# A change to a kernel

A Trainium2 kernel in raw Bass. Each change is traced through the code before it is run; then its result is given, and at the end why.

## The inputs

From the reference program:

~~~python
D_MODEL = 1024
BATCH = 1
SEQ = 256
DEPTH = 2
HEAD_DIM = 64
EPS = 1e-6
SWA_Q_HEADS = 8
SWA_KV_HEADS = 2
SWA_GROUP = SWA_Q_HEADS // SWA_KV_HEADS
WINDOW = 128
BLOCK = 128
SWA_WIDTH = SWA_Q_HEADS * HEAD_DIM
KV_WIDTH = SWA_KV_HEADS * HEAD_DIM
SSM_WIDTH = D_MODEL // 2
SSM_GROUP_CH = 16
SSM_GROUPS = SSM_WIDTH // SSM_GROUP_CH
SSM_STATE = 64
DT_MIN = 0.001
DT_MAX = 0.1
EVEN_IN = SWA_WIDTH + 2 * KV_WIDTH + SSM_WIDTH
EVEN_MIX = SWA_WIDTH + SSM_WIDTH
SB_HEADS = D_MODEL // HEAD_DIM
SB_WIDTH = SB_HEADS * HEAD_DIM
SB_BLOCK = 128
D_FF = -(-8 * D_MODEL // (3 * 256)) * 256
N_EVEN = (DEPTH + 1) // 2
N_ODD = DEPTH // 2
DEPTH_2 = 1
M_HEADS = 4
M_HEAD_DIM = 128
M_WIDTH = M_HEADS * M_HEAD_DIM
CONV_W = 4
CHUNK = 128
A_HEADS = 8
A_HEAD_DIM = 64
A_WIDTH = A_HEADS * A_HEAD_DIM
DIL_PATTERNS = ((128, 1), (512, 4), (2048, 16))
N_BUCKETS = 32
MAX_DISTANCE = 2048
MIX_WIDTH = M_WIDTH + A_WIDTH
IN_COLS = 3 * M_WIDTH + 2 * M_HEADS + 3 * A_WIDTH
PEER_HEADS = 8
def setup_inputs(seed=0):
    out = dict(first_inputs(seed))
    for name, value in second_inputs(seed + 1).items():
        if name != "x":
            out[name + "_2"] = value
    return out
def setup_inputs(seed=0):
    import zlib
    import numpy as np
    out = dict(_drawn_inputs(seed))
    spreads = {}
    factors = {'even_norm': 7.186,
     'q_norm': 8.0,
     'k_norm': 8.0,
     'sinks': 4.777,
     'ssm_a_re': 8.0,
     'ssm_b_re': 3.072,
     'ssm_b_im': 3.118,
     'ssm_c_re': 3.052,
     'ssm_c_im': 3.043,
     'ssm_b_glu': 8.0,
     'odd_norm': 4.078,
     'norm1_g_2': 4.67,
     'conv_b_2': 6.433,
     'ig_b_2': 200.0,
     'mh_norm_g_2': 8.0,
     'skip_m_2': 8.0,
     'qn_g_2': 8.0,
     'kn_g_2': 8.0,
     'norm2_g_2': 8.0,
     'w_query_2': 5.814,
     'sub_keys1_2': 5.986,
     'sub_keys2_2': 5.9,
     'expert_u_2': 6.449,
     'expert_v_2': 5.792}
    for name, (base, spread) in spreads.items():
        noise = np.random.default_rng([zlib.crc32(name.encode()), seed]).standard_normal(out[name].shape)
        drawn = base * np.exp(spread * noise) if base else spread * noise
        out[name] = __import__('jax').numpy.asarray(drawn.astype(out[name].dtype))
    for name, factor in factors.items():
        out[name] = (out[name] * factor).astype(out[name].dtype)
    return out
~~~

## The kernel

This version passes the check below. Parts that the changes do not touch are left out, as marked.

~~~python
from contextlib import ExitStack
import numpy as np
import concourse.bass as bass
from concourse import mybir
P = 128
D = 1024
T = 256
NT = T // P
KC = D // P
RING = 3
UNROLL = 2 * RING
FC = 2816 // P
HD = 64
SG = 16
NH = 8
MH = 4
PH = 8
# ... lines 18 to 34 left out
ROUND = 12582912.0
PI_LO = 3.1415925
STAGES = 6
NORMS = ["even_norm", "mlp0_norm", "odd_norm", "mlp1_norm", "mix_norm", "peer_norm"]
LASTS = [("even", "out", 7), ("mlp0", "down", FC - 1), ("odd", "out", 7), ("mlp1", "down", FC - 1),
         ("mix", "out", 3), ("peer", "v", NE1 - 1)]
STAGE_OF = {"mlp0": 1, "mlp1": 3}
EVEN_HEADS = [(n // 2, n % 2, 4, HD * (n % 2)) for n in range(NH)]
# ... lines 43 to 52 stand in the diff
        names.extend([(n, "gate", 0), (n, "up", 0)])
        for c in range(1, FC):
            names.extend([(n, "gate", c), (n, "up", c), (n, "down", c - 1)])
        names.append((n, "down", FC - 1))
    names += [("even", "u", j) for j in range(4)] + [("even", "k", 0)]
    names += [("even", "q", j) for j in range(4)] + [("even", "v", 0)]
    names += [("even", "out", j) for j in range(4)] + [("even", "glu", j) for j in range(2)]
    names += [("even", "out", j) for j in range(4, 8)]
# ... lines 61 to 74 left out
AT = {name: n for n, name in enumerate(STRIPS)}
NS = len(STRIPS)
CONST = {}
PARAM = {}
def _columns(table, widths):
    at = 0
    for name, width in widths:
        table[name] = (at, at + width)
# ... lines 83 to 91 stand in the diff
    ("log_dt", SG), ("ssm_d", 4), ("b_glu", 4), ("conv_w", 16), ("conv_b", 4), ("ig_b", 1),
    ("fg_b", 1), ("mh_norm", MH), ("skip", MH), ("qn", 4), ("kn", 4)])
def build(nc, A, out):
    with ExitStack() as ctx:
        def sb(name, shape, dt=F32):
            return ctx.enter_context(nc.sbuf_tensor(name, shape, dt))
        def sem(name):
            return ctx.enter_context(nc.semaphore(name))
# ... lines 100 to 105 left out
        hT_hi = sb("hT_hi", [P, KC, T], F32R)
        hT_lo = sb("hT_lo", [P, KC, T], F32R)
        a_hi = sb("a_hi", [P, 2, T], F32R)
        a_lo = sb("a_lo", [P, 2, T], F32R)
        const = sb("const", [P, N_CONST])
        param = sb("param", [P, N_PARAM])
# ... lines 112 to 119 left out
        def k(name, a=0, b=None):
            lo, hi = CONST[name]
            return const[:, lo + a:(hi if b is None else lo + b)]
        def prm(name, a=0, b=None):
            lo, hi = PARAM[name]
            return param[:, lo + a:(hi if b is None else lo + b)]
# ... lines 126 to 138 left out
        ident = k("ident")
        ones = k("ones")
# ... lines 141 to 150 left out
        e_sq = L(5, T)
# ... lines 152 to 163 left out
        e_y = L(4, T)
        e_mixT = L(KC, T)
# ... lines 166 to 176 left out
        o_mixT = L(KC, T)
# ... lines 178 to 206 left out
        m_mixT = L(KC, T)
# ... lines 208 to 240 left out
        mix_high = sem("mix_high")
# ... lines 242 to 272 left out
        y_high = sem("y_high")
        y_low = sem("y_low")
        glu_sig = sem("glu_sig")
        glu_out = sem("glu_out")
# ... lines 277 to 337 left out
        def half_tiles(eng, first, step, more=None):
            with eng.Fori(0, HALF // UNROLL) as i:
                for u in range(UNROLL):
                    step(first + u, i)
            for e in range(HALF // UNROLL * UNROLL, HALF if more is None else HALF + more):
                step(first + e, None)
        n_strips = AT[LASTS[STAGES - 1]] + 1
        def small_load(eng, name, dst, src):
            eng.dma_start(dst, src).then_inc(small_in[SMALL.index(name)], 16)
        def small_wait(eng, name):
            eng.wait_ge(small_in[SMALL.index(name)], 16 * SMALL_N[name])
        @block.sync
        def _(sp):
            for n in range(RING):
                sp.dma_start(ring[:, n, :], A["strips"][n]).then_inc(strip_landed[n], 16)
            rounds = n_strips // RING
            with sp.Fori(1, rounds) as i:
                for j in range(RING):
                    sp.wait_ge(low_ready, RING * i + (j + 1 - RING))
                    sp.dma_start(ring[:, j, :], A["strips"][RING * i + j]).then_inc(strip_landed[j], 16)
            for n in range(rounds * RING, n_strips):
                sp.wait_ge(low_ready, n + 1 - RING)
                sp.dma_start(ring[:, n % RING, :], A["strips"][n]).then_inc(strip_landed[n % RING], 16)
# ... lines 361 to 364 left out
        def _(pe):
            def split(n, i=None):
                pe.wait_ge(low_ready, n + 1 if i is None else UNROLL * i + (n + 1))
                return w_hi[:, n % RING, :], w_lo[:, n % RING, :]
# ... lines 369 to 375 left out
            def strip_fm(out, w, fresh=None):
                for c in range(KC):
                    input_ready(fresh, c)
                    cols = slice(c * P, (c + 1) * P)
                    mm = mm3(out, w[0][:, cols], w[1][:, cols], hT_hi[:, c, :], hT_lo[:, c, :],
                             c == 0, c == KC - 1)
# ... lines 382 to 389 left out
            def proj_fm(name, fresh=None):
                w = split(AT[name])
                strip_fm(ps[:, proj_bank(), 0:T], w, fresh)
            def proj_tm(name):
                w = split(AT[name])
                b = proj_bank()
                for a in range(NT):
                    for c in range(KC):
                        cols, tok = slice(c * P, (c + 1) * P), slice(a * P, (a + 1) * P)
                        mm = mm3(ps[:, b, tok], hT_hi[:, c, tok], hT_lo[:, c, tok], w[0][:, cols],
                                 w[1][:, cols], c == 0, c == KC - 1)
                mm.then_inc(strip_done, 1)
            def proj_tm_pair(name, g, fresh=None):
                b = proj_bank()
                for half in range(2):
                    w = split(AT[name + (2 * g + half,)])
                    for a in range(NT):
                        for c in range(4):
                            input_ready(fresh, 4 * half + c)
                            cols, tok = slice(c * T, (c + 1) * T), slice(a * P, (a + 1) * P)
                            mm = mm3(ps[:, b, a * T:(a + 1) * T], hT_hi[:, 4 * half + c, tok],
                                     hT_lo[:, 4 * half + c, tok], w[0][:, cols], w[1][:, cols],
# ... lines 412 to 414 left out
            def norm(i):
                for a in range(NT):
                    pe.wait_ge(diag_ready, NT * i + a + 1)
                    for c in range(KC):
# ... lines 419 to 421 left out
                        if a == NT - 1 and c % 2:
                            mm.then_inc(turned, 1)
            def rows(w, hi, lo, first, last):
                for a in range(NT):
                    for b in range(2):
                        tok, cols = slice(a * P, (a + 1) * P), slice(b * 512, (b + 1) * 512)
                        mm = mm3(ps[:, 2 * a + b, :], hi[:, tok], lo[:, tok], w[0][:, cols],
                                 w[1][:, cols], first, last, skip_group_check=True)
# ... lines 430 to 441 stand in the diff
                                   start=(c == 0), stop=(c == chunks - 1))
                mm.then_inc(sq_summed, 1)
            def head_spread(rows, table, chunks, bank):
                table = table.rearrange("p a b -> p (a b)")
                for n, c in enumerate(chunks):
                    mm = pe.matmul(ps[:, bank + n // 2, (n % 2) * T:(n % 2 + 1) * T],
                                   table[0:16, c * P:(c + 1) * P], rows[0:16, 0, :], start=True, stop=True)
# ... lines 449 to 460 left out
            def attention_out(t, heads, v, probs_s, pT):
                pe.wait_ge(probs, t + 1)
                for n in range(NH):
                    if n >= 4:
                        pe.wait_ge(pT_out, NH * t + n - 3)
                    for b in range(3):
                        mm = pe.transpose(ps[:, n % 4, b * P:(b + 1) * P],
                                          probs_s[:, n, b * P:(b + 1) * P], ident)
# ... lines 469 to 479 left out
                                   stop=True, skip_group_check=True)
                    if n % 2:
                        mm.then_inc(pv_done, 1)
            def even():
                for j in range(4):
                    proj_fm(("even", "u", j), None if j else 0)
                proj_fm(("even", "k", 0))
# ... lines 487 to 492 stand in the diff
                pe.wait_ge(rs_ready, 1)
                head_spread(e_rt, e_rt[:, 1:5, :], range(5), 1)
                def bu(c):
                    if c >= 2:
                        pe.wait_ge(bu_used, c - 1)
                    lo = 32 * (c % 4)
                    for part in range(2):
# ... lines 500 to 503 left out
                def y(c):
                    pe.wait_ge(back, c + 1)
                    if c == 0:
                        pe.wait_ge(cw_ready, 1)
                    lo = 32 * (c % 4)
                    for part in range(2):
                        mm = pe.matmul(ps[lo:lo + 32, 4 + (c // 4) % 2, 0:T], e_CW[:, part, c, :],
                                       e_h[:, c % 4, part, :], start=(part == 0),
                                       stop=(part == 1), skip_group_check=True)
                    mm.then_inc(y_done, 1)
                small_wait(pe, "ssm")
                bu(0)
                bu(1)
                attention(0, e_qk, EVEN_HEADS)
                for c in range(SG):
                    if c >= 4 and c % 4 == 0 and c >= 8:
# ... lines 520 to 534 stand in the diff
                    for j in range(2):
# ... lines 536 to 544 stand in the diff
                    for part in range(2):
                        strip_fm(ps[:, bank + 2 * part, 0:T], split(strip + part, i),
                                 None if part else fresh)
                def down(strip, c, i=None):
                    w = split(strip, i)
                    pe.wait_ge(ff_ready, FC * n + c + 1 if i is None else 2 * i + (FC * n + c + 1))
                    first = i is None and c == 0
                    rows(w, a_hi[:, c % 2, :], a_lo[:, c % 2, :], first, i is None and c == FC - 1)
# ... lines 553 to 564 left out
            def odd():
# ... lines 566 to 579 left out
                def cum(j):
                    pe.wait_ge(sp_masked, j + 1)
                    for h in (2 * j, 2 * j + 1):
                        pe.matmul(ps[:, h % 4, 0:3 * P], k("neg_tri"), o_sp[:, h % 4, :], start=False,
                                  stop=False, skip_group_check=True)
                        mm = pe.matmul(ps[:, h % 4, P:T], k("neg_ones"), o_sp[:, h % 4, T:3 * P],
# ... lines 586 to 609 left out
                out_rows(1, "odd", range(2))
                ov(7)
                out_rows(1, "odd", range(2, KC))
            def mix():
# ... lines 614 to 619 left out
                for n in range(3):
                    mm = pe.transpose(ps[:, 7, n * MH:(n + 1) * MH],
                                      m_row[0:MH, 7 if n == 2 else 3, (n % 2) * P:(n % 2 + 1) * P],
                                      ident[0:MH, 0:MH])
                mm.then_inc(cols_done, 1)
                small_wait(pe, "mix")
# ... lines 626 to 651 left out
                for h in range(MH):
                    pe.matmul(ps[:, h, :], k("head_row", h * P, (h + 1) * P)[0:MH],
# ... lines 654 to 664 left out
                for h in range(MH):
# ... lines 666 to 670 left out
                    for at, l0, l1 in ((0, vh[:, 0, :], vh[:, 1, :]), (T, ones, ones)):
# ... lines 672 to 678 left out
                out_rows(2, "mix", range(3), MIX_ORDER)
                pe.wait_ge(hm_sq, 1)
                for h in range(MH):
                    mm = pe.matmul(ps[0:MH, 4, 0:T], k("all_sel", MH * h, MH * h + MH), m_dn[:, h, :],
                                   start=(h == 0), stop=(h == MH - 1))
                mm.then_inc(hm_summed, 1)
                out_rows(2, "mix", [3], MIX_ORDER)
                pe.wait_ge(rs_ready, 3)
                for h in range(MH):
                    mm = pe.matmul(ps[:, 4 + h // 2, (h % 2) * T:(h % 2 + 1) * T],
                                   k("head_row", h * P, (h + 1) * P)[0:MH], m_row[0:MH, 9, :], start=True,
                                   stop=True)
                mm.then_inc(hm_wide, 1)
                out_rows(2, "mix", range(4, KC), MIX_ORDER)
            def peer():
                first = nproj[0]
                small_wait(pe, "keys")
                def key_scores(s):
                    pe.wait_ge(evac, first + s + 1)
# ... lines 698 to 712 left out
                def up(e, i=None):
                    w = split(base + e, i)
# ... lines 715 to 738 left out
                for n in range(3):
                    for a in range(NT):
                        mm = pe.transpose(ps[:, 6 + n // 2, (n % 2) * T + a * P:(n % 2) * T + (a + 1) * P],
                                          xn[:, 0, n * T + a * P:n * T + (a + 1) * P], ident)
# ... lines 743 to 747 left out
                for c in range(KC):
                    for a in range(NT):
                        pe.matmul(ps[:, c // 2, (c % 2) * T + a * P:(c % 2) * T + (a + 1) * P],
                                  x_s[:, a, c * P:(c + 1) * P], ident, start=(c % 2 == 0 and a == 0),
                                  stop=False, skip_group_check=True)
                base = AT[("peer", "v", 0)]
                def down(e, i=None):
                    w = split(base + e, i)
                    pe.wait_ge(ff_ready, 2 * FC + e + 1 if i is None else UNROLL * i + (2 * FC + e + 1))
                    for c in range(KC):
# ... lines 758 to 762 left out
                def down_and_gate(e, i):
                    down(e, i)
                    scatter(1, e, i)
                half_tiles(pe, 0, down_and_gate)
                half_tiles(pe, HALF, down)
                pe.wait_ge(yT_out, 2)
                for c in range(KC):
                    for a in range(NT):
# ... lines 771 to 777 stand in the diff
                norm(n)
                body()
# ... lines 780 to 787 stand in the diff
            ch = Chain(sc, act_chain)
            nproj = [0]
            split = [0]
            def high(n, i=None):
                sc.wait_ge(strip_landed[n % RING], 16 * (n // RING + 1) if i is None
                           else 32 * i + 16 * (n // RING + 1))
                if i is not None:
                    sc.wait_ge(strip_done, UNROLL * i + (n + 1 - RING))
                elif n >= RING:
                    sc.wait_ge(strip_done, n + 1 - RING)
                sc.activation(w_hi[:, n % RING, :], ring[:, n % RING, :], ACT.Copy).then_inc(high_ready, 1)
            def high_to(n):
# ... lines 800 to 812 stand in the diff
                high_to(first + (1 if i else RING - 1))
                for a in range(NT):
                    if i:
                        sc.wait_ge(x_ready, 4 * (i - 1) + 2 * (a + 1))
                    ch.link(sc.activation(xn[:, a, :], x_s[:, a, :], ACT.Square, accum_out=stat[:, a:a + 1]))
                    sc.activation(stat[:, 2 + a:3 + a], stat[:, a:a + 1], ACT.Sqrt, bias=k("eps"),
                                  scale=1.0 / D).then_inc(roots, 1)
                if i == 3:
                    small_load(sc, "mix", m_bias.rearrange("p a b -> p (a b)"), A["rel"])
                    small_load(sc, "mix", m_wqk.rearrange("p a b c -> p (a b c)"), A["wqk"])
                    small_load(sc, "mix", m_rt[0:16, 4:8, :].rearrange("p a b -> p (a b)"), A["head_rows"])
                if i == 5:
                    small_load(sc, "keys", keys_s.rearrange("p a b -> p (a b)"), A["keys"])
                for c in range(KC // 2):
                    sc.wait_ge(turned, 4 * i + c + 1)
                    for cc in range(2):
                        ins = sc.activation(hT_hi[:, 2 * c + cc, :], ps[:, norm_bank(i, c), cc * T:(cc + 1) * T],
                                            ACT.Copy, scale=prm(NORMS[i], 2 * c + cc, 2 * c + cc + 1))
                    ins.then_inc(hT_high, 1)
                high_to(first + RING - 1)
            def out_of(name, dst, src=None, func=ACT.Copy, width=T, **kw):
                high_to(AT[name] + RING - 1)
# ... lines 835 to 847 left out
            def attention_out(t, pT, mixT, at):
                for n in range(NH):
                    sc.wait_ge(pT_done, NH * t + n + 1)
                    sc.activation(pT[:, n, :], ps[:, n % 4, 0:3 * P], ACT.Copy).then_inc(pT_out, 1)
                for j in range(4):
                    sc.wait_ge(pv_done, 4 * t + j + 1)
                    sc.activation(mixT[:, at + j, :], ps[:, j % 2, 0:T], ACT.Copy).then_inc(pv_out, 1)
            def even():
# ... lines 856 to 861 left out
                for j in range(4):
                    out_of(("even", "u", j), e_uT[:, j, :])
                out_of(("even", "k", 0), e_qk[:, 4, :])
                for j in range(4):
                    out_of(("even", "q", j), e_qk[:, j, :])
                out_of(("even", "v", 0), e_v.rearrange("p a b -> p (a b)"))
                sc.wait_ge(sq_summed, 1)
                sc.activation(e_rt[0:16, 0, :], ps[0:16, 0, 0:T], ACT.Sqrt, bias=k("eps")[0:16],
                              scale=1.0 / HD).then_inc(rt_ready, 1)
# ... lines 871 to 877 stand in the diff
                    sc.activation(e_y[:, j, :], e_y[:, j, :], ACT.Gelu_apprx_tanh).then_inc(y_gelu, 1)
                    if j == 0:
# ... lines 880 to 893 stand in the diff
                def silu(strip, c, i=None):
                    sc.wait_ge(strip_done, strip + 1 if i is None else UNROLL * i + (strip + 1))
                    sc.activation(f_silu[:, c % 2, :], ps[:, 4 + c % 2, 0:T], ACT.Silu).then_inc(silu_ready, 1)
                silu(base, 0)
                high_to(base + 3)
                with sc.Fori(0, (FC - 2) // 2) as i:
                    for u in range(2):
                        at = base + 2 + 3 * u
# ... lines 902 to 905 left out
                split[0] = base + 2 + 3 * (FC - 2) + 2
                at = base + 2 + 3 * (FC - 2)
                high_to(at + 2)
                silu(at, FC - 1)
                high_to(at + 3)
            def odd():
# ... lines 912 to 926 left out
                def ov_copy(j):
                    sc.wait_ge(ov_done, j + 1)
                    sc.activation(o_mixT[:, j, :], ps[:, 6 + j % 2, 0:T], ACT.Copy).then_inc(ov_out, 1)
# ... lines 930 to 938 left out
                mix_split(1, o_mixT, range(6))
                weights(7)
                high_to(AT[("odd", "out", 1)])
# ... lines 942 to 944 left out
                mix_split(1, o_mixT, range(6, KC))
                high_to(AT[("odd", "out", 7)])
            def mix():
                r = m_row[0:MH]
                high_to(AT[("mix", "if", 0)] + RING - 1)
# ... lines 950 to 964 left out
                sc.activation(m_rc.rearrange("p a b -> p (a b)"), ps[:, 7, 0:3 * MH],
                              ACT.Copy).then_inc(cols_out, 1)
# ... lines 967 to 969 left out
                for h in range(MH):
                    sc.wait_ge(qkm_done, h + 1)
                    ch.add(sc.activation(m_qm[:, h, :], ps[:, h, 0:T], ACT.Copy))
                    sc.activation(m_km[:, h, :], ps[:, h, T:2 * T], ACT.Copy,
# ... lines 974 to 979 left out
                sc.activation(m_rt[0:16, 0, :], ps[0:16, 6, 0:T], ACT.Sqrt, bias=k("eps")[0:16],
# ... lines 981 to 1000 left out
                mix_split(2, m_mixT, MIX_ORDER[:4])
                high_to(AT[("mix", "out", MIX_ORDER[4])])
                sc.wait_ge(hm_summed, 1)
                sc.activation(r[:, 9, :], ps[0:MH, 4, 0:T], ACT.Sqrt, bias=k("eps")[0:MH],
                              scale=1.0 / P).then_inc(rt_ready, 1)
                high_to(AT[("mix", "out", MIX_ORDER[5])])
                sc.wait_ge(ym_ready, 1)
                mix_split(2, m_mixT, MIX_ORDER[4:])
                high_to(AT[("mix", "out", MIX_ORDER[7])])
            def peer():
                def key_copy(s):
                    sc.wait_ge(key_done, s + 1)
                    sc.activation(r_sc[:, s].rearrange("p a b -> p (a b)"), ps[:, 6 + s % 2, 0:T],
                                  ACT.Copy).then_inc(key_out, 1)
# ... lines 1015 to 1029 left out
                high_to(base + RING - 2)
# ... lines 1031 to 1047 left out
                def act_high(e, i=None):
                    src = act[:, e, :] if i is None else act[:, bass.ds(UNROLL * i + e, 1), :].rearrange(
                        "p a t -> p (a t)")
                    sc.activation(a_hi[:, e % 2, :], src, ACT.Copy).then_inc(a_high, 1)
# ... lines 1052 to 1061 left out
                sc.activation(xn[:, 1, :], ps[:, 2:4, :].rearrange("p a b -> p (a b)"),
                              ACT.Copy).then_inc(yT_out, 1)
            for n, body in enumerate([even, lambda: mlp(0, "mlp0"), odd, lambda: mlp(1, "mlp1"), mix,
                                      peer][:STAGES]):
                norm(n)
                body()
        @block.vector
        def _(ve):
            ch = Chain(ve, dve_chain)
            def tt(o, a, b, op):
                return ve.tensor_tensor(o, a, b, op)
            def low(n, i=None):
# ... lines 1074 to 1084 stand in the diff
                    for a in range(NT):
                        if a == 0:
                            ve.wait_ge(first_half, i)
                        else:
                            ve.wait_ge(strip_done, AT[LASTS[i - 1]] + 1)
                        for b in range(2):
                            v = x_s[:, a, b * 512:(b + 1) * 512]
# ... lines 1092 to 1098 stand in the diff
                    ch.link(ve.reciprocal(stat[:, 4 + a:5 + a], stat[:, 2 + a:3 + a]))
                    ve.tensor_scalar(scale_diag[:, a, :], ident, stat[:, 4 + a:5 + a], None,
                                     ALU.mult).then_inc(diag_ready, 1)
                for c in range(KC // 2):
                    ve.wait_ge(hT_high, 4 * i + c + 1)
                    for cc in range(2):
                        j = 2 * c + cc
                        ins = ve.scalar_tensor_tensor(out=hT_lo[:, j, :], in0=ps[:, norm_bank(i, c), cc * T:(cc + 1) * T],
                                                      scalar=prm(NORMS[i], j, j + 1),
                                                      in1=hT_hi[:, j, :].bitcast(F32), op0=ALU.mult,
# ... lines 1109 to 1112 left out
            def invert(n, rows):
                ve.wait_ge(rt_ready, n)
                ve.reciprocal(rows, rows).then_inc(rs_ready, 1)
# ... lines 1116 to 1145 left out
            def softmax_out(t, S, sm, count, sink):
# ... lines 1147 to 1151 left out
                    ch.add(ve.tensor_reduce(sm[:, 1, at:at + NH], s, AX, ALU.add))
                ch.wait()
                if sink:
                    ch.link(tt(sm[:, 1, :], sm[:, 1, :], sm[:, 2, :], ALU.add))
                ch.link(ve.reciprocal(sm[:, 3, :], sm[:, 1, :]))
                for s, at, w in parts:
                    ins = tt(s, s, bc(sm[:, 3, at:at + NH], 2, [P, NH, w]), ALU.mult)
                    if at == 0:
# ... lines 1160 to 1165 stand in the diff
                ch.add(tt(p(2), prm("a_im"), p(0), ALU.mult))
                tt(p(1), prm("a_re"), p(0), ALU.mult).then_inc(prm_dve, 1)
                ve.wait_ge(prm_dve, 1)
                ch.link(ve.tensor_scalar(p(4), p(2), INV_2PI, None, ALU.mult))
                ch.link(ve.tensor_scalar(p(4), p(4), ROUND, None, ALU.add))
                ch.link(ve.tensor_scalar(p(4), p(4), -ROUND, None, ALU.add))
                ch.link(ve.scalar_tensor_tensor(out=p(5), in0=p(4), scalar=-C1, in1=p(2), op0=ALU.mult, op1=ALU.add))
                ch.link(ve.scalar_tensor_tensor(out=p(5), in0=p(4), scalar=-C2, in1=p(5), op0=ALU.mult, op1=ALU.add))
# ... lines 1174 to 1208 left out
                while n < T:
                    if n == P:
                        ve.wait_ge(evac, 9)
                        tt(e_sq, e_qk, e_qk, ALU.mult).then_inc(sq_ready, 1)
# ... lines 1213 to 1232 left out
                def ssm(c):
# ... lines 1234 to 1248 left out
                def y(j):
                    ve.wait_ge(y_done, 4 * j + 4)
                    ve.scalar_tensor_tensor(out=e_y[:, j, :], in0=e_uT[:, j, :], scalar=prm("ssm_d", j, j + 1),
                                            in1=ps[:, 4 + j % 2, 0:T], op0=ALU.mult,
                                            op1=ALU.add).then_inc(y_sum, 1)
                ssm(0)
                ssm(1)
                mask = k("window_mask")
                softmax_in(0, e_S, e_sm, lambda n: (mask[:, 0:P], mask[:, P:3 * P]), prm("sinks"))
                for c in range(2, 6):
                    ssm(c)
                softmax_out(0, e_S, e_sm, None, True)
                for c in range(6, SG):
                    ssm(c)
# ... lines 1263 to 1269 stand in the diff
                y(2)
# ... lines 1271 to 1281 stand in the diff
                    at = lambda v: v if i is None else 2 * i + v
                    ve.wait_ge(strip_done, strip + 1 if i is None else UNROLL * i + (strip + 1))
                    ve.wait_ge(silu_ready, at(FC * n + c + 1))
                    tt(f_act[:, c % 2, :], f_silu[:, c % 2, :], ps[:, 6 + c % 2, 0:T],
                       ALU.mult).then_inc(a_ready, 1)
                    ve.wait_ge(a_ready, at(FC * n + c + 1))
                    ve.tensor_copy(a_hi[:, c % 2, :], f_act[:, c % 2, :]).then_inc(a_high, 1)
                    ve.wait_ge(a_high, at(FC * n + c + 1))
# ... lines 1290 to 1306 left out
            def odd():
# ... lines 1308 to 1326 left out
                mix_split(1, o_mixT)
            def mix():
# ... lines 1329 to 1359 left out
                small_wait(ve, "mix")
# ... lines 1361 to 1373 left out
                softmax_out(1, m_S, m_sm, k("dilated_count"), False)
# ... lines 1375 to 1381 left out
                mix_split(2, m_mixT, range(4), MIX_ORDER)
# ... lines 1383 to 1396 left out
                mix_split(2, m_mixT, range(4, KC), MIX_ORDER)
# ... lines 1398 to 1401 left out
            def peer():
# ... lines 1403 to 1434 left out
                iota16 = k("iota", 0, TOPK).unsqueeze(1).unsqueeze(1).broadcast_to(big)
                for a in range(NT):
                    for part in range(2):
                        at = r_hlf[:, part, a * P:(a + 1) * P].rearrange("p (h k) -> p h k", h=PH)
                        keys = r_if[:, a, part:2 * PH:2, :]
                        ch.link(tt(tmp, at.unsqueeze(3).broadcast_to(big), iota16, ALU.is_equal))
                        ch.link(tt(tmp, tmp, keys.unsqueeze(2).broadcast_to(big), ALU.mult))
# ... lines 1442 to 1451 left out
                ch.add(ve.tensor_copy(iota_b[:, :], k("iota")))
# ... lines 1453 to 1510 left out
            for n, body in enumerate([even, lambda: mlp(0, "mlp0"), odd, lambda: mlp(1, "mlp1"), mix,
# ... lines 1512 to 1520 left out
        def _(po):
# ... lines 1522 to 1526 left out
            def lows(first, last):
                for n in range(AT[first], AT[last] + 1):
                    low(n)
            lows(STRIPS[0], ("even", "v", 0))
# ... lines 1531 to 1543 left out
            po.wait_ge(low_ready, AT[("even", "out", 4)])
            lows(("even", "out", 4), ("even", "out", 7))
# ... lines 1546 to 1576 left out
def _constants():
# ... lines 1578 to 1581 left out
    put("ident", np.eye(P))
    put("ones", np.ones((P, P)))
    put("head_sel", (j % 16 == 2 * (j // 16) + i // HD) * 1.0)
    put("all_sel", np.tile(np.eye(MH).reshape(1, -1), (P, 1)))
    put("neg_tri", (i >= j) * -1.0)
    put("neg_ones", -np.ones((P, P)))
    put("iota", np.broadcast_to(j, (P, P)))
# ... lines 1589 to 1596 left out
    put("dilated_count", count)
    put("dilated_mask", np.where(count > 0, 0.0, -BIG))
    put("head_row", np.repeat(np.eye(MH), P, axis=1))
    put("eps", np.full((P, 1), EPS))
# ... lines 1601 to 1606 left out
def _layout(v):
    f = {n: np.asarray(a) for n, a in v.items()}
    strips = np.empty((NS, P, D), np.float32)
    def cols(w, at, rows=D):
        w = w[:, at]
        return w.reshape(rows // P, P, w.shape[1]).transpose(1, 0, 2).reshape(P, -1)
# ... lines 1613 to 1616 left out
    for j in range(4):
        put(("even", "u", j), cols(w, 768 + P * j + ar(P)))
        put(("even", "q", j), cols(w, np.concatenate([HD * j + ar(HD), HD * (j + 4) + ar(HD)])))
    put(("even", "k", 0), cols(w, 512 + ar(P)))
    put(("even", "v", 0), cols(w, 640 + ar(P)))
    for j in range(2):
        put(("even", "glu", j), cols(f["ssm_w_glu"][0], 256 * j + ar(256), 512))
    w = f["even_w_out"][0]
    for j in range(8):
        rows = np.concatenate([HD * j + ar(HD), HD * (j + 4) + ar(HD)]) if j < 4 else P * j + ar(P)
        put(("even", "out", j), w[rows])
# ... lines 1628 to 1637 left out
    def put_pairs(name, w, first, n):
        for j in range(n):
            rows = D // 2 * (j % 2)
            put(name + (j,), cols(w[rows:rows + D // 2], first + T * (j // 2) + ar(T), D // 2))
# ... lines 1642 to 1646 left out
    for part, first in at.items():
        for j in range(4):
            put(("mix", part, j), cols(w, first + P * j + ar(P)))
    gates = np.zeros((P, KC, P), np.float32)
    gates[:, :, 0:MH] = cols(w, 1536 + ar(MH)).reshape(P, KC, MH)
    gates[:, :, FG_AT:FG_AT + MH] = cols(w, 1536 + MH + ar(MH)).reshape(P, KC, MH)
# ... lines 1653 to 1655 left out
    u = f["expert_u_2"][0].reshape(NE1, P, KC, P)
    first = AT[("peer", "u", 0)]
    strips[first:first + NE1] = u.transpose(0, 3, 2, 1).reshape(NE1, P, D)
    first = AT[("peer", "v", 0)]
    strips[first:first + NE1] = f["expert_v_2"][0].reshape(NE1, P, D)
    param = np.zeros((P, N_PARAM), np.float32)
    def prm(name, w):
        param[:w.shape[0], PARAM[name][0]:PARAM[name][1]] = w
# ... lines 1664 to 1676 left out
    order = [n // 2 + 4 * (n % 2) for n in range(NH)]
    prm("sinks", np.broadcast_to(f["sinks"][0][order], (P, NH)))
    prm("conv_w", f["conv_w_2"][0].reshape(4, 4, P).transpose(2, 1, 0).reshape(P, 16))
    prm("ig_b", f["ig_b_2"][0][:, None])
    param[FG_AT:FG_AT + MH, PARAM["fg_b"][0]] = f["fg_b_2"][0]
# ... lines 1682 to 1689 left out
    keys = np.stack([f[f"sub_keys{n}_2"][0].transpose(2, 0, 1).reshape(P, D) for n in (1, 2)], 1)
# ... lines 1691 to 1694 left out
    return {"strips": strips, "const": _constants(), "param": param, "ssm_b": ssm_b.reshape(P, D),
            "ssm_c": ssm_c.reshape(P, D), "head_rows": head_rows, "keys": keys.reshape(P, 2 * D), "wqk": wqk.reshape(P, D),
            "rel": np.ascontiguousarray(rel).reshape(P, NH * T), "x": f["x"]}
def kernel(**inputs):
# ... lines 1699 to 1703 left out
    A = {n[3:]: nc.dram_tensor(n, a.shape, F32, kind="ExternalInput").ap() for n, a in arrays.items()}
    out = nc.dram_tensor("out", (1, T, D), F32, kind="ExternalOutput").ap()
    build(nc, A, out)
    return run_bass_kernel_spmd(nc, [arrays], core_ids=[0]).results[0]["out"]
~~~

## The check

Each version is built for the chip and then run in the instruction-level simulator with its race detector on. The run must end, and the outputs must be finite and agree with the reference within bounds. A version can fail by a data race, a semaphore race, a deadlock, NaN or inf, wrong values, a read of memory that it has not written, or a refusal by the build. The simulator fills memory that was never written with NaN and refuses most reads of bytes that still belong to an earlier tile.

## Change 1, to the kernel above

~~~diff
--- before.py
+++ after.py
@@ -43,10 +43,11 @@
 MIX_HEADS = [(n // 2, n % 2, 4 + n // 2, HD * n) for n in range(NH)]
 EXP_AT = 6
 FG_AT = 32
+EVEN_SLOTS = (4, 5, 6, 7, 4, 5, 6, 7)
 MIX_ORDER = (4, 5, 6, 7, 0, 1, 2, 3)
 GATE_EVAC = 10 + 20
-SMALL = ["x", "const", "param", "ssm", "keys", "mix"]
-SMALL_N = {"x": 1, "const": 1, "param": 1, "ssm": 3, "keys": 1, "mix": 3}
+SMALL = ["x", "first", "const", "param", "ssm", "keys", "mix"]
+SMALL_N = {"x": 1, "first": 1, "const": 1, "param": 1, "ssm": 3, "keys": 1, "mix": 3}
 def strip_names():
     names = []
     def mlp(n):
@@ -83,9 +84,10 @@
         at += width
     return at
 N_CONST = _columns(CONST, [
-    ("ident", P), ("ones", P), ("head_sel", P), ("all_sel", MH * MH), ("neg_tri", P), ("neg_ones", P), ("iota", P),
+    ("ident", P), ("eps", 1), ("ones", P), ("head_sel", P), ("all_sel", MH * MH), ("neg_tri", P), ("neg_ones", P), ("iota", P),
     ("window_mask", 3 * P), ("strict_mask", 3 * P), ("causal_mask", 3 * P), ("dilated_mask", 3 * P),
-    ("dilated_count", 3 * P), ("head_row", MH * P), ("eps", 1), ("tokens", 0)])
+    ("dilated_count", 3 * P), ("head_row", MH * P)])
+N_FIRST = P + 1
 N_PARAM = _columns(PARAM, [
     ("even_norm", KC), ("mlp0_norm", KC), ("odd_norm", KC), ("mlp1_norm", KC), ("mix_norm", KC),
     ("peer_norm", KC), ("q_norm", 1), ("k_norm", 1), ("sinks", NH), ("a_re", SG), ("a_im", SG),
@@ -430,12 +432,12 @@
                     if last and a == 0:
                         mm.then_inc(first_half, 1)
                 mm.then_inc(strip_done, 1)
-            def out_rows(i, name, ns, order=range(KC)):
+            def out_rows(i, name, ns, order=range(KC), slots=range(KC)):
                 for n in ns:
                     j = order[n]
                     pe.wait_ge(mix_low, KC * i + n + 1)
-                    rows(split(AT[(name, "out", j)]), hT_hi[:, j, :], hT_lo[:, j, :], n == 0,
-                         n == KC - 1)
+                    rows(split(AT[(name, "out", j)]), hT_hi[:, slots[j], :], hT_lo[:, slots[j], :],
+                         n == 0, n == KC - 1)
             def head_sums(sq, chunks, bank):
                 for c in range(chunks):
                     mm = pe.matmul(ps[0:16, bank, 0:T], k("head_sel", 16 * c, 16 * c + 16), sq[:, c, :],
@@ -487,6 +489,7 @@
                 for j in range(4):
                     proj_fm(("even", "q", j))
                 proj_tm(("even", "v", 0))
+                small_wait(pe, "const")
                 pe.wait_ge(sq_ready, 1)
                 head_sums(e_sq, 5, 0)
                 small_wait(pe, "ssm")
@@ -520,15 +523,15 @@
                         pe.wait_ge(y_sum, c // 4 - 1)
                     if c == 0:
                         pe.wait_ge(evac, nproj[0])
-                    y(c)
                     if c + 2 < SG:
                         bu(c + 2)
+                    y(c)
                     if c == 6:
                         attention_out(0, EVEN_HEADS, e_v, e_S, e_PT)
                     if 10 <= c < 14:
                         if c == 10:
                             pe.wait_ge(pv_out, 4)
-                        out_rows(0, "even", [c - 10])
+                        out_rows(0, "even", [c - 10], slots=EVEN_SLOTS)
                 pe.wait_ge(y_low, 4)
                 for s in range(2):
                     w = split(AT[("even", "glu", s)])
@@ -536,9 +539,9 @@
                         for c in range(4):
                             cols = slice(c * T + j * P, c * T + (j + 1) * P)
                             mm = mm3(ps[:, 4 + s, j * T:(j + 1) * T], w[0][:, cols], w[1][:, cols],
-                                     hT_hi[:, 4 + c, :], hT_lo[:, 4 + c, :], c == 0, c == 3)
+                                     hT_hi[:, c, :], hT_lo[:, c, :], c == 0, c == 3)
                     mm.then_inc(strip_done, 1)
-                out_rows(0, "even", range(4, 8))
+                out_rows(0, "even", range(4, 8), slots=EVEN_SLOTS)
             def mlp(n, name):
                 base = AT[(name, "gate", 0)]
                 def gate_up(strip, bank, i=None, fresh=None):
@@ -771,7 +774,7 @@
                         mm = pe.transpose(ps[:, 4 + 2 * a + c // 4, (c % 4) * P:(c % 4 + 1) * P],
                                           xn[:, c // 4, (c % 4) * T + a * P:(c % 4) * T + (a + 1) * P], ident)
                 mm.then_inc(out_turned, 1)
-            small_wait(pe, "const")
+            small_wait(pe, "x")
             for n, (name, body) in enumerate([("even", even), ("mlp0", lambda: mlp(0, "mlp0")),
                                               ("odd", odd), ("mlp1", lambda: mlp(1, "mlp1")),
                                               ("mix", mix), ("peer", peer)][:STAGES]):
@@ -780,8 +783,9 @@
         @block.scalar
         def _(sc):
             small_load(sc, "x", x_s[:, :, :], A["x"].rearrange("b (a p) d -> p (b a) d", p=P))
+            small_load(sc, "first", const[:, 0:N_FIRST], A["const"][:, 0:N_FIRST])
             small_load(sc, "param", param[:, :], A["param"])
-            small_load(sc, "const", const[:, :], A["const"])
+            small_load(sc, "const", const[:, N_FIRST:], A["const"][:, N_FIRST:])
             small_load(sc, "ssm", e_B.rearrange("p a b c -> p (a b c)"), A["ssm_b"])
             small_load(sc, "ssm", e_C.rearrange("p a b c -> p (a b c)"), A["ssm_c"])
             small_load(sc, "ssm", e_rt[0:16, 1:5, :].rearrange("p a b -> p (a b)"), A["head_rows"])
@@ -800,13 +804,13 @@
                 for m in range(split[0], min(n + 1, n_strips)):
                     high(m)
                 split[0] = max(split[0], n + 1)
-            def mix_split(i, mixT, js):
+            def mix_split(i, mixT, js, slots=range(KC)):
                 for j in js:
-                    sc.activation(hT_hi[:, j, :], mixT[:, j, :], ACT.Copy).then_inc(mix_high, 1)
+                    sc.activation(hT_hi[:, slots[j], :], mixT[:, j, :], ACT.Copy).then_inc(mix_high, 1)
             def norm(i):
                 if i == 0:
                     small_wait(sc, "x")
-                    small_wait(sc, "const")
+                    small_wait(sc, "first")
                     small_wait(sc, "param")
                 first = 0 if i == 0 else AT[LASTS[i - 1]] + 1
                 ch.add(sc.activation(stat[:, 6:7], k("eps"), ACT.Sqrt))
@@ -871,7 +875,7 @@
                 softmax(0, e_S, e_sm, True)
                 attention_out(0, e_PT, e_mixT, 0)
                 sc.wait_ge(pv_out, 4)
-                mix_split(0, e_mixT, range(4))
+                mix_split(0, e_mixT, range(4), EVEN_SLOTS)
                 high_to(AT[("even", "out", 2)])
                 for j in range(4):
                     sc.wait_ge(y_sum, j + 1)
@@ -880,14 +884,16 @@
                         high_to(AT[("even", "glu", 1)])
                 sc.wait_ge(y_gelu, 4)
                 for j in range(4):
-                    sc.activation(hT_hi[:, 4 + j, :], e_y[:, j, :], ACT.Copy).then_inc(y_high, 1)
+                    sc.activation(hT_hi[:, j, :], e_y[:, j, :], ACT.Copy).then_inc(y_high, 1)
+                high_to(AT[("even", "out", 4)])
                 for s in range(2):
                     sc.wait_ge(strip_done, AT[("even", "glu", s)] + 1)
                     for j in range(2):
                         sc.activation(e_sq[:, 2 * s + j, :], ps[:, 4 + s, j * T:(j + 1) * T], ACT.Sigmoid,
                                       bias=prm("b_glu", 2 * s + j, 2 * s + j + 1)).then_inc(glu_sig, 1)
-                sc.wait_ge(glu_out, 1)
-                mix_split(0, e_mixT, range(4, 8))
+                    high_to(AT[("even", "out", 5 + s)])
+                    sc.wait_ge(glu_out, s + 1)
+                    mix_split(0, e_mixT, range(4 + 2 * s, 6 + 2 * s), EVEN_SLOTS)
                 high_to(AT[("even", "out", 7)])
             def mlp(n, name):
                 base = AT[(name, "gate", 0)]
@@ -1074,11 +1080,11 @@
                 ve.wait_ge(high_ready, n + 1 if i is None else UNROLL * i + (n + 1))
                 tt(w_lo[:, n % RING, :], ring[:, n % RING, :], w_hi[:, n % RING, :].bitcast(F32),
                    ALU.subtract).then_inc(low_ready, 1)
-            def mix_split(i, mixT, ns=range(KC), order=range(KC)):
+            def mix_split(i, mixT, ns=range(KC), order=range(KC), slots=range(KC)):
                 for n in ns:
                     j = order[n]
                     ve.wait_ge(mix_high, KC * i + n + 1)
-                    tt(hT_lo[:, j, :], mixT[:, j, :], hT_hi[:, j, :].bitcast(F32),
+                    tt(hT_lo[:, slots[j], :], mixT[:, j, :], hT_hi[:, slots[j], :].bitcast(F32),
                        ALU.subtract).then_inc(mix_low, 1)
             def norm(i):
                 if i:
@@ -1092,7 +1098,7 @@
                             tt(v, v, ps[:, 2 * a + b, :], ALU.add).then_inc(x_ready, 1)
                 else:
                     small_wait(ve, "x")
-                    small_wait(ve, "const")
+                    small_wait(ve, "first")
                     small_wait(ve, "param")
                 for a in range(NT):
                     ve.wait_ge(roots, NT * i + a + 1)
@@ -1160,6 +1166,7 @@
                         ch.add(ins)
                 ins.then_inc(probs, 1)
             def even():
+                small_wait(ve, "const")
                 small_wait(ve, "ssm")
                 p = lambda n: e_p[:, n, :]
                 ve.wait_ge(prm_act, 1)
@@ -1263,7 +1270,7 @@
                     if c % 4 == 0 and c >= 8:
                         y(c // 4 - 2)
                     if c == 9:
-                        mix_split(0, e_mixT, range(4))
+                        mix_split(0, e_mixT, range(4), slots=EVEN_SLOTS)
                         ve.wait_ge(low_ready, AT[("even", "out", 0)])
                     if 9 <= c < 15:
                         low(AT[("even", "out", 0)] + c - 9)
@@ -1271,11 +1278,13 @@
                 y(3)
                 for j in range(4):
                     ve.wait_ge(y_high, j + 1)
-                    tt(hT_lo[:, 4 + j, :], e_y[:, j, :], hT_hi[:, 4 + j, :].bitcast(F32),
+                    tt(hT_lo[:, j, :], e_y[:, j, :], hT_hi[:, j, :].bitcast(F32),
                        ALU.subtract).then_inc(y_low, 1)
-                ve.wait_ge(glu_sig, 4)
-                tt(e_mixT[:, 4:8, :], e_y, e_sq[:, 0:4, :], ALU.mult).then_inc(glu_out, 1)
-                mix_split(0, e_mixT, range(4, KC))
+                for s in range(2):
+                    ve.wait_ge(glu_sig, 2 * s + 2)
+                    tt(e_mixT[:, 4 + 2 * s:6 + 2 * s, :], e_y[:, 2 * s:2 * s + 2, :],
+                       e_sq[:, 2 * s:2 * s + 2, :], ALU.mult).then_inc(glu_out, 1)
+                    mix_split(0, e_mixT, range(4 + 2 * s, 6 + 2 * s), slots=EVEN_SLOTS)
             def mlp(n, name):
                 base = AT[(name, "gate", 0)]
                 def combine(strip, c, i=None):
~~~

### Trace

1. The diff, hunk by hunk.
   - Constants: `EVEN_SLOTS = (4,5,6,7,4,5,6,7)`, and a new small-load name "first" with count 1.
   - CONST table: `eps` moves to column 128, zero-width "tokens" goes, and `N_FIRST` = 129.
   - PE `out_rows`: reads `hT_hi`/`hT_lo` at `slots[j]`.
   - PE `even`: `small_wait(pe, "const")` before `head_sums`.
   - PE state-space loop: `bu(c + 2)` before `y(c)`; slots passed to the out rows.
   - PE glu: reads hT chunks 0..3 instead of 4..7.
   - PE start: waits "x" instead of "const".
   - ACT: const loaded as two DMAs; `mix_split` with slots; `norm(0)` waits "first"; y halves go to slots 0..3; the glu tail is interleaved per s with `high_to`.
   - DVE: `mix_split` with slots; "first" in `norm(0)`, "const" at the start of `even`; y lows to slots 0..3; glu product split in two, so `glu_out` reaches 2.

2. Const split: are all columns written, and before their readers? `ident` is 0..127 and `eps` is 128, so `const[:, 0:N_FIRST]` holds exactly both. The second DMA covers 129 to the end. The ranges are disjoint and each has its own semaphore: "first" reaches 16 and "const" reaches 16. The Trainium skill's DMA page warns that only the full 16 means landed data and that two DMAs in flight must not share an ambiguous count. Each wait here is `16 * SMALL_N[name]`, with one DMA for "first" and one for "const", so that is met. The list that builds `small_in` is left out.

3. Who reads const before waiting?
   - ACT `norm(0)` reads `k("eps")`, after "first".
   - DVE `norm(0)` reads `ident`, after "first".
   - PE `norm(0)` starts at `pe.wait_ge(diag_ready, NT * i + a + 1)`. That increment comes from DVE, after its "first" and "x" waits, so any `ident` read there is covered. The matmul lines themselves are left out.
   - PE `head_sums` reads `head_sel`, after the new `small_wait(pe, "const")`. The projections before it read only `w` and hT.
   - DVE `mask = k("window_mask")` is after `small_wait(ve, "const")` in `even`.
   - ACT's printed reads in `even` are `k("eps")[0:16]` only.

   Column offsets shift by one fp32 word. Element alignment is 4 bytes, so operands stay legal. A printed use of "tokens" does not exist; the unseen tail of `_constants` cannot be judged.

4. PE's "x" wait: `x_s` is written by one DMA with count 16, and `small_wait(pe, "x")` precedes `norm(0)`. Closed.

5. `bu(c + 2)` before `y(c)`: can PE stall for ever? `bu(n)` waits `bu_used >= n - 1`, so at c it needs `c + 1`, which is `ssm(c)` having consumed `bu(c)`.
   - c=0: `bu(2)` needs `bu_used >= 1`, from `ssm(0)`, whose input `bu(0)` was issued before the loop.
   - c=8: PE waits `y_sum >= 1`, which DVE gives in `y(0)` after `ssm(8)`. `bu(8)` went out at c=6 and `y_done >= 4` was met at c=3. Then `bu(10)` needs `bu_used >= 9`, then `y(8)` needs `back >= 9`.
   - c=12: `y_sum >= 2` comes after `ssm(12)`; `bu(12)` went out at c=10.
   - c=13: `bu(15)` needs `bu_used >= 14`; c=14 and c=15 issue none.

   `e_h[:, c % 4]` has four slots, so the write of it behind `back >= c+1` can need at most `y(c-4)`, already issued. No cycle arises.

6. Does the move lose an ordering? Before, `bu(c+2)` followed `back >= c+1`, which made `bu_used` nearly redundant; now `bu_used` alone guards the bu PSUM slot. Two bu results are outstanding from `bu(0)` and `bu(1)`, so `bu(c+2)` reuses the place of `bu(c)`, and the wait names exactly `ssm(c)`. Which DVE instruction increments `bu_used`, and the bu banks, are left out. The count and the name agree with the reuse distance. The `y` banks 4 and 5 keep their guards: `pe.wait_ge(y_sum, c // 4 - 1)` stands before both calls.

7. Attention halves into slots 4..7: are the old hT chunks free? ACT writes them after `pv_done`, which PE gives after all even projections. DVE writes `hT_lo` at the same slots after `mix_high`. PE reads `slots[j]` = 4..7 for j=0..3 after `mix_low >= j+1`. Writer and reader indices match.

8. y into slots 0..3: last readers of those chunks were the projections, far earlier on PE. ACT reaches the write after `y_gelu >= 4`, hence after `y_done`. PE glu reads `hT_hi[:, c, :]`, c=0..3, after `y_low >= 4`. Out rows 0..3 now read slots 4..7, so they cannot collide with the y writes.

9. Second attention-slot use: ACT `mix_split(0, e_mixT, range(4 + 2 * s, ...))` writes slots 4,5 then 6,7. Could out rows 0..3 still be reading them? ACT waits `strip_done >= AT[glu s] + 1`; the strip order is out0..3, glu0, glu1, out4..7. The Trainium skill's TensorE page says matmuls complete in program order, so `strip_done` for glu0 means out3 finished. Glu1 may be running during s=0, but it reads slots 0..3 only. That is disjoint. DVE's `hT_lo` write follows through `mix_high`.

10. Ring pacing, with out3 = n, glu0 = n+1, glu1 = n+2, out4 = n+3.
    - `high_to(out4)` needs `strip_done >= n+1`: out3 done, at PE c=13, which needs no later ACT work. Its y inputs are only `e_CW` and `e_h`, and its low for out3 is DVE at c=12.
    - `high_to(out5)` after s=0 needs n+2: glu0 done, already waited.
    - `high_to(out6)` after s=1 needs n+3: glu1 done, already waited.
    - `high_to(out7)` needs n+4: out4 done. PE out4 needs `mix_low >= 5`, supplied in s=0, and its low from the Pool engine after `low_ready >= AT[out4]`.

    Landing needs `low_ready` of the strip three back: out4 needs out3's low, out7 needs out4's. Each strip is split once, since `split[0]` advances monotonically.

11. Glu handshake. s=0: two sigmoids give `glu_sig` 2; DVE multiplies `e_y[:, 0:2]` by `e_sq[:, 0:2]` and `glu_out` is 1; ACT emits `mix_high` 5,6; DVE waits 5,6 and emits `mix_low` 5,6. s=1: `glu_sig` 4, `glu_out` 2, `mix_high` 7,8. DVE's reread of its own `e_mixT` result passes through `glu_out` and `mix_high`, so this same-engine read-after-write is ordered; the Trainium skill says that same-engine waits are often required. ACT writes `e_sq[:, 2:4]` while DVE may finish with 0:2; disjoint. Total `mix_high` and `mix_low` stay at 8, matching `KC * i` for later stages.

12. PSUM: ACT reads bank 4 for s=0 while PE writes bank 5 for glu1. For s=1 ACT reads bank 5 while out4 may write banks 0..3. No shared bank. Sigmoid s=1 reads bank 5 only after `strip_done` for glu1.

13. `low_ready` has two incrementers: DVE handles out0..glu1, then Pool waits `AT[out4]` before out4. The earlier highs do not let Pool start sooner than that wait. No ambiguous count.

14. Weighing: no printed line yields a fault. The riskiest new access is `bu(c + 2)` overwriting PSUM before `back`, closed by `pe.wait_ge(bu_used, c - 1)` in `bu`, with the increment's site unseen. The next is slots 4,5 being rewritten during glu1, closed by the `strip_done` wait on glu0 and glu's reads at 0..3. The forecast is a pass.

Verdict before the run: it passes the check (chance of passing: 83 in 100).

### Result

The version passed the check.

## Why change 1 passed

A near version failed with a data race:

~~~text
RaceCondition: Single-core race (core 0)
WRITE(hT_hi) without proper synchronization with prior op READ(hT_hi) which is PE instruction #496, but this WRITE is only synchronized with PE instructions through #482.
Prior Instruction I-686 :  PE Matmult out=[dt.float32@ps_set+2816:[[4096, 128], [1, 256]]] in=[dt.float32r@hT_hi_set+1024:[[2048, 128], [1, 256]], dt.float32r@w_lo_set+128:[[3072, 128], [1, 128]]] start_tensor_calc=False stop_tensor_calc=False tile_size=(128, 128) tile_position=(0, 0) 
[cut]
~~~

From that version to this one (the hunks that bear on the fault; 11 others are left out):

~~~diff
--- before.py
+++ after.py
@@ -44,8 +44,9 @@
 EXP_AT = 6
 FG_AT = 32
+EVEN_SLOTS = (4, 5, 6, 7, 4, 5, 6, 7)
 MIX_ORDER = (4, 5, 6, 7, 0, 1, 2, 3)
 GATE_EVAC = 10 + 20
-SMALL = ["x", "const", "param", "ssm", "keys", "mix"]
-SMALL_N = {"x": 1, "const": 1, "param": 1, "ssm": 3, "keys": 1, "mix": 3}
+SMALL = ["x", "first", "const", "param", "ssm", "keys", "mix"]
+SMALL_N = {"x": 1, "first": 1, "const": 1, "param": 1, "ssm": 3, "keys": 1, "mix": 3}
 def strip_names():
     names = []
@@ -529,5 +532,5 @@
                         if c == 10:
                             pe.wait_ge(pv_out, 4)
-                        out_rows(0, "even", [c - 10])
+                        out_rows(0, "even", [c - 10], slots=EVEN_SLOTS)
                 pe.wait_ge(y_low, 4)
                 for s in range(2):
@@ -537,7 +540,7 @@
                             cols = slice(c * T + j * P, c * T + (j + 1) * P)
                             mm = mm3(ps[:, 4 + s, j * T:(j + 1) * T], w[0][:, cols], w[1][:, cols],
-                                     hT_hi[:, 4 + c, :], hT_lo[:, 4 + c, :], c == 0, c == 3)
+                                     hT_hi[:, c, :], hT_lo[:, c, :], c == 0, c == 3)
                     mm.then_inc(strip_done, 1)
-                out_rows(0, "even", range(4, 8))
+                out_rows(0, "even", range(4, 8), slots=EVEN_SLOTS)
             def mlp(n, name):
                 base = AT[(name, "gate", 0)]
@@ -872,5 +876,5 @@
                 attention_out(0, e_PT, e_mixT, 0)
                 sc.wait_ge(pv_out, 4)
-                mix_split(0, e_mixT, range(4))
+                mix_split(0, e_mixT, range(4), EVEN_SLOTS)
                 high_to(AT[("even", "out", 2)])
                 for j in range(4):
@@ -881,5 +885,5 @@
                 sc.wait_ge(y_gelu, 4)
                 for j in range(4):
-                    sc.activation(hT_hi[:, 4 + j, :], e_y[:, j, :], ACT.Copy).then_inc(y_high, 1)
+                    sc.activation(hT_hi[:, j, :], e_y[:, j, :], ACT.Copy).then_inc(y_high, 1)
                 high_to(AT[("even", "out", 4)])
                 for s in range(2):
@@ -890,5 +894,5 @@
                     high_to(AT[("even", "out", 5 + s)])
                     sc.wait_ge(glu_out, s + 1)
-                    mix_split(0, e_mixT, range(4 + 2 * s, 6 + 2 * s))
+                    mix_split(0, e_mixT, range(4 + 2 * s, 6 + 2 * s), EVEN_SLOTS)
                 high_to(AT[("even", "out", 7)])
             def mlp(n, name):
@@ -1274,5 +1279,5 @@
                 for j in range(4):
                     ve.wait_ge(y_high, j + 1)
-                    tt(hT_lo[:, 4 + j, :], e_y[:, j, :], hT_hi[:, 4 + j, :].bitcast(F32),
+                    tt(hT_lo[:, j, :], e_y[:, j, :], hT_hi[:, j, :].bitcast(F32),
                        ALU.subtract).then_inc(y_low, 1)
                 for s in range(2):
~~~

The weakest place is the split glu tail. After `sc.wait_ge(strip_done, AT[("even", "glu", s)] + 1)` with s=0, ACT knows only that glu strip 0 is done, yet `mix_split(0, e_mixT, range(4 + 2 * s, 6 + 2 * s), EVEN_SLOTS)` already writes hT chunks 4 and 5 while PE may run glu strip 1.

What keeps it right is that glu now reads `hT_hi[:, c, :], hT_lo[:, c, :]`, chunks 0 to 3, where y is now put. The old attention data in 4 and 5 is finished, since out 0 to 3 precede glu strip 0 on PE.

The near version has the same split tail but reads `hT_hi[:, 4 + c, :]`. Its message names that read: `hT_hi_set+1024` is chunk 4 (4·256), and `ps_set+2816` is 5·512+256, bank 5, j=1, so glu strip 1 with c=0. The write is likely ACT's first tail copy, into chunk 4; the message cuts before naming its instruction. In the kernel before the change, `ve.wait_ge(glu_sig, 4)` held every tail write until both glu strips were done.

The deciding rule is the message's: a write must be synchronized with the earlier read. The wait on `strip_done` for s=0 covers glu strip 0 only.

The trace in hindsight. The forecast was right. Step 9 decided it: glu strip 1 "may be running during s=0, but it reads slots 0..3 only", which is exactly the overlap the near version's message reports. No step's conclusion is false, but step 11 allows an overlap that cannot occur: `sc.wait_ge(glu_out, s + 1)` at s=0 makes DVE's product over `e_sq[:, 0:2]` complete before ACT writes `e_sq[:, 2:4]`. Steps 5 and 6 rested on left-out lines: the site of the `bu_used` increment, the banks of `bu`, what `ssm` reads and writes, and the Pool engine's loop that writes `e_h` and gives `back`. Step 3 rested on the unprinted `norm` matmuls, step 2 on the list that builds `small_in`. The pass settles those doubts for the simulator only; nothing on the chip was run. Step 14 put `bu(c + 2)` ahead of the slot rewrite as the riskiest access, while the near run shows the rewrite was the place that broke.

To carry over. When a joint wait is split into halves so that the first half's results are written early, check that the second half's reads, still in flight, use other chunks of the buffer being rewritten.
